# A change to a kernel

A Trainium2 kernel in raw Bass. Each change is traced through the code before it is run; then its result is given, and at the end why.

## The inputs

From the reference program:

~~~python
D_MODEL = 1024
BATCH = 1
SEQ = 256
DEPTH = 2
HEAD_DIM = 64
N_DIFF_HEADS = 4
DIFF_V_DIM = 2 * HEAD_DIM
DIFF_QK = N_DIFF_HEADS * 2 * HEAD_DIM
DIFF_WIDTH = N_DIFF_HEADS * DIFF_V_DIM
N_FOX_HEADS = 8
FOX_WIDTH = N_FOX_HEADS * HEAD_DIM
N_BUCKETS = 32
MAX_DISTANCE = 128
Q_BLOCK = 128
N_KEYS = 128
N_EXPERTS = N_KEYS * N_KEYS
PEER_HEADS = 8
PEER_TOPK = 16
PEER_QDIM = 256
PEER_HALF = PEER_QDIM // 2
TOKEN_BLOCK = 128
EPS = 1e-6
IN_SIZES = (DIFF_QK, DIFF_QK, DIFF_WIDTH, FOX_WIDTH, FOX_WIDTH, FOX_WIDTH, N_FOX_HEADS, D_MODEL, D_MODEL)
IN_WIDTH = sum(IN_SIZES)
CTX_LEN = 256
GRID_W = 64
N_MOD = 9
D_FF = 2816
FNET_GROUPS = 4
FNET_GROUP_DIM = 128
FNET_DIM = FNET_GROUPS * FNET_GROUP_DIM
NA_HEADS = 8
NA_HEAD_DIM = 64
NA_DIM = NA_HEADS * NA_HEAD_DIM
NA_KH = 8
NA_KW = 16
AB_IN_DIM = FNET_DIM + 3 * NA_DIM
AB_OUT_DIM = FNET_DIM + NA_DIM
MLA_HEADS = 8
MLA_NOPE = 128
MLA_ROPE = 64
MLA_V = 128
MLA_Q_RANK = 384
MLA_KV_RANK = 128
ROPE_BASE = 10000.0
def setup_inputs(seed=0):
    out = dict(first_inputs(seed))
    for name, value in second_inputs(seed + 1).items():
        if name != "x":
            out[name + "_2"] = value
    return out
def setup_inputs(seed=0):
    import zlib
    import numpy as np
    out = dict(_drawn_inputs(seed))
    spreads = {}
    factors = {'b_forget': 2.676,
     'diff_subln_g': 4.432,
     'norm2_g': 6.366,
     'final_norm_g': 2.815,
     'norm_g_2': 8.0,
     'ab_rpb_2': 8.0,
     'mla_g_q_2': 8.0,
     'mla_g_kv_2': 26.296,
     'final_g_2': 7.883}
    for name, (base, spread) in spreads.items():
        noise = np.random.default_rng([zlib.crc32(name.encode()), seed]).standard_normal(out[name].shape)
        drawn = base * np.exp(spread * noise) if base else spread * noise
        out[name] = __import__('jax').numpy.asarray(drawn.astype(out[name].dtype))
    for name, factor in factors.items():
        out[name] = (out[name] * factor).astype(out[name].dtype)
    return out
~~~

## The kernel

This version passes the check below. Parts that the changes do not touch are left out, as marked.

~~~python
import math
from contextlib import ExitStack
import numpy as np
import concourse.bass as bass
from concourse import mybir
F32 = mybir.dt.float32
F32R = mybir.dt.float32r
U32 = mybir.dt.uint32
ALU = mybir.AluOpType
ACT = mybir.ActivationFunctionType
AX = mybir.AxisListType.X
P = 128
D = 1024
KD = D // P
S = 256
NB = S // P
# ... lines 17 to 19 left out
NH = 8
# ... lines 21 to 45 left out
for _L in range(DEPTH):
    PLAN += [(f"{n}{_L}", f"{n}{_L}", c, False) for n, c in (
        ("vv", 8), ("dq", 4), ("dk", 4), ("fq", 4), ("fk", 4), ("gt", 16), ("mo", 8), ("ou", 8), ("wq", 16))]
# ... lines 49 to 103 left out
    for L in range(DEPTH):
        last = [-1] * (PR + 2)
# ... lines 106 to 117 left out
        return False
    if Q == QUADS - 1:
        return s % 2 == 0
    if L == 0:
        return s != 1 if Q < QUADS // 2 and Q % 2 == 0 else s % 2 == 0
    return s % 2 == 0 if Q < QUADS // 2 or Q % 2 == 0 else s == 2
def pe_sums(L, p):
    return sum(on_pe(0, i) for i in range(PAIRS * L)) + sum(on_pe(L, i) for i in range(p))
def dve_sums(L, p):
    return PAIRS * L + p - pe_sums(L, p)
def route_at(b, h):
    return PH * b + h
def scored_at(b, h):
    return 2 * b + h if h < EARLY_HEADS else 2 * h + b
def program(nc, io, place):
    with ExitStack() as ctx:
        sem = lambda name: ctx.enter_context(nc.semaphore(name))
        def sb(stack, name, shape, dt=F32):
            return stack.enter_context(nc.sbuf_tensor(name, shape, dt))
        bank = [ctx.enter_context(nc.psum_tensor(f"bank{i}", [P, 512], F32)) for i in range(8)]
        first, raw_before, split_before, order = {}, {}, {}, []
        n_raw = n_split = 0
        for name, src, n, split in PLAN:
            first[name], raw_before[name], split_before[name] = len(order), n_raw, n_split
            for t in range(n):
# ... lines 143 to 148 stand in the diff
        unit_done = sem("unit_done")
        n_sq, n_tok, n_tr, n_eva, n_evd, t_ready = (sem(n) for n in (
            "norm_squares", "norm_scaled", "norm_transposed", "norm_evac_low", "norm_evac_high", "t_ready"))
        pj_ev, v_eva, v_evd = sem("proj_evac"), sem("v_evac_act"), sem("v_evac_dve")
        ff_mm, fg_d, fg_a, cum_mm, cT_ev = (sem(n) for n in (
            "forget_mm", "forget_dve", "forget_act", "cumsum_mm", "cumsum_evac"))
        lam_d, lam_a = sem("lambda_dve"), sem("lambda_act")
        ada_full = [sem(f"ada_full{i}") for i in range(4)]
        silu_done, ada_used, mod_d = sem("cond_silu"), sem("ada_used"), sem("mods_dve")
        a_lg, a_mt, a_ex, a_rc, a_wt, a_tr, a_cp, a_pv, a_out = (sem(n) for n in (
            "att_logits", "att_max", "att_exp", "att_recip", "att_weights", "att_transposed", "att_copied",
            "att_values", "att_out"))
        ds_sq, ds_r, ds_n, ds_tr, dT_ev = (sem(n) for n in (
            "subln_squares", "subln_rstd", "subln_scaled", "subln_transposed", "subln_evac"))
        sig_done, mg_d, ou_first, xo = sem("gate_sigmoid"), sem("merge_dve"), sem("out_first_block"), sem("x_after_attention")
        c_rows = sem("forget_rows")
        vv_first, wq_half, wq_half_ev = sem("v_first_block"), sem("query_first_block"), sem("query_first_block_evac")
        wq_ev, sc_mm, sc_ev = sem("query_evac"), sem("scores_mm"), sem("scores_evac")
        rt, rt_fin, rt_exp, idx_ready = sem("route_dve"), sem("route_gates"), sem("route_exp"), sem("idx_ready")
        pair_full = [sem(f"pair_full{i}") for i in range(PR + 2)]
        dots_done, gelu_done, w_done, dg_done, vp_done, vd_done, xg = (sem(n) for n in (
            "dots_done", "gelu_done", "weights_done", "diag_done", "sums_pe", "sums_dve", "x_after_peer"))
        c_sq, c_st, c_rs, c_ap, c_hd = (sem(n) for n in (
            "ctx_squares", "ctx_stat", "ctx_rstd", "ctx_applied", "ctx_h"))
        c_sg, c_gt, c_f, c_res = (sem(n) for n in ("ctx_sigmoid", "ctx_gated", "ctx_f", "ctx_residual"))
        ab_ev, ab_v, ab_f1, ab_f1c, ab_f2, ab_y = (sem(n) for n in (
            "ab_evac", "ab_v_evac", "fft_channels", "fft_channels_evac", "fft_tokens", "fft_evac"))
        kv_ev, kv_d = sem("ctx_kv_evac"), sem("ctx_kv_normed")
        warm_src = sem("idle_matmul_source")
# ... lines 178 to 184 left out
        hT = sb(ctx, "hT", [P, KD, S])
# ... lines 186 to 194 left out
        qkT = sb(block1, "qkT", [P, 24, S])
        xc = sb(block1, "xc", [P, KD, S])
        x = sb(block1, "x", [P, NB, D])
        one = {n: sb(block1, n + "_sb", list(io[n].shape)) for n in (
            "norm1_g", "norm2_g", "final_norm_g", "subln_g", "lam", "keysT", "iota16")}
        biases = sb(block1, "biases", [P, 2 * D])
        one["relb"] = biases[:, 0:4 * S].rearrange("p (h t) -> p h t", t=S)
        one["causal"] = biases[:, 4 * S:5 * S]
        one["tri"] = biases[:, 5 * S:7 * S].rearrange("p (b t) -> p b t", t=S)
        one["w_ff"] = biases[:, 1792:1920].rearrange("p (l k h) -> p l k h", l=DEPTH, k=KD)
        fg = biases[:, 1920:1984].rearrange("p (a t) -> p a t", a=4)
        one["b_forget"] = biases[:, 1984:2000].rearrange("p (l h) -> p l h", l=DEPTH)
# ... lines 207 to 238 left out
        sc0 = qkT[:, 16:24, :].rearrange("p h (two n) -> p h two n", two=2)
# ... lines 240 to 242 left out
        cT = oneh[0:NH, :, :, :].rearrange("p a b c -> p (a b c)")[:, 0:S]
        f_c = qkT
        x_warm, tdft_tile = qkT[:, 23, :], keep["tdft"][:, 0, 0, :]
# ... lines 246 to 256 left out
        def mm_unit(pe, name, t, out, act_T):
            w = slot(pe, name, t)
            for k in range(KD):
                last = pe.matmul(out, w[:, k * P:(k + 1) * P], act_T[:, k, :], start=(k == 0), stop=(k == KD - 1))
            last.then_inc(unit_done, 1)
# ... lines 262 to 268 left out
        def att_copy(act, J, nt, tb0):
# ... lines 270 to 272 left out
            act.activation(pt[:, J % 2, 0:nt * P], bank[tb0 + J % 2][:, 0:nt * P], ACT.Copy).then_inc(a_cp, 1)
# ... lines 274 to 295 left out
                src = pr[:, J % 2, cols] if biased else bank[lb + J % 2][:, cols]
                last = act.activation(pr[:, J % 2, cols], src, ACT.Exp, bias=stat[:, J % 2, m:m + 1],
                                      scale=-1.0 if biased else 1.0, accum_out=stat[:, J % 2, 4 + m:5 + m])
            last.then_inc(a_ex, 1)
        def att_weights(dve, J, g, nk, mix=None):
            dve.wait_ge(a_ex, J + 1)
            rc = stat[:, J % 2, 8:8 + g]
            dve.reciprocal(rc, stat[:, J % 2, 4:4 + g]).then_inc(a_rc, 1)
            dve.wait_ge(a_rc, 2 * J + 1)
            p0 = pr[:, J % 2, 0:nk]
            p1 = pr[:, J % 2, nk:2 * nk] if g == 2 else None
            if mix is not None:
                dve.tensor_scalar(p1, p1, rc[:, 1:2], mix, ALU.mult, ALU.mult).then_inc(a_rc, 1)
                dve.wait_ge(a_rc, 2 * J + 2)
                dve.scalar_tensor_tensor(out=p0, in0=p0, scalar=rc[:, 0:1], in1=p1, op0=ALU.mult,
                                         op1=ALU.add).then_inc(a_wt, 1)
            elif g == 2:
                dve.tensor_scalar(p0, p0, rc[:, 0:1], None, ALU.mult).then_inc(a_rc, 1)
                dve.tensor_scalar(p1, p1, rc[:, 1:2], None, ALU.mult).then_inc(a_wt, 1)
            else:
                dve.sem_inc(a_rc, 1)
                dve.tensor_scalar(p0, p0, rc[:, 0:1], None, ALU.mult).then_inc(a_wt, 1)
        def sync(sp):
            for b in range(NB):
                sp.dma_start(x[:, b, :], io["x"][:, b, :]).then_inc(x_in[b], 16)
            for u, (row, split, value) in enumerate(order):
# ... lines 322 to 328 stand in the diff
                if u >= RING:
# ... lines 330 to 336 stand in the diff
            if i == PR:
                return att[:, :, :, :].rearrange("p a b c -> p (a b c)")
            return biases[:, :] if L else ctxKV[:, :]
        def spare_read(eng, i):
            p = last_in(0, i)
            if on_pe(0, p):
                eng.wait_ge(vp_done, pe_sums(0, p) + 1)
            else:
                eng.wait_ge(vd_done, dve_sums(0, p) + 1)
        def gpsimd(pool):
            for L in range(DEPTH):
                if L:
                    pool.wait_ge(xg, 4 * L)
                else:
                    for b in range(NB):
                        pool.wait_ge(x_in[b], 16)
                for i, (layer, t, _) in enumerate(ADA[L]):
                    u = ADA_AT[L] + i
                    if i >= 4:
                        pool.wait_ge(ada_used, ada_products(u - 3))
                    pool.dma_start(ada_w[u % 4], io["ada"][layer * NMOD * KD + t]).then_inc(ada_full[u % 4], 16)
                for p in range(PAIRS):
                    N, b = PAIRS * L + p, p // SLOTS
                    if p % TOPK == 0:
                        pool.wait_ge(idx_ready, 16 * L + p // TOPK + 1)
                    place_, _, before = PLACES[N]
                    if before < 0 and place_ >= PR - 1:
                        pool.wait_ge(unit_done, used(f"ou{L}", 7))
                    if before >= 0:
                        if on_pe(L, before):
                            pool.wait_ge(vp_done, pe_sums(L, before) + 1)
                        else:
                            pool.wait_ge(vd_done, dve_sums(L, before) + 1)
                    pool.indirect_dma_start(
                        out=pair_at(L, place_), out_offset=None, in_=io[f"expert_uv{L}"],
                        in_offset=bass.IndirectOffsetOnAxis(ap=idx[:, b, p % SLOTS:p % SLOTS + 1], axis=0)
                    ).then_inc(pair_full[place_], 16)
            late_loads(pool)
        def pair_rows(eng, L, p, v):
            place_, turn, _ = PLACES[PAIRS * L + p]
            eng.wait_ge(pair_full[place_], 16 * turn)
            return pair_at(L, place_)[:, v * D:(v + 1) * D]
        def pe_transposes(pe, z, b):
            if z % 2:
                pe.wait_ge(xo, 4 * (z // 2) + 2 * b + 2)
            else:
                pe.wait_ge(n_tok, z + b + 1)
            src = x[:, b, :] if z % 2 else n_place(z, b)
            for c in range(2):
                for k in range(4):
                    last = pe.transpose(bank[n_bank(z, b) + c][:, k * P:(k + 1) * P],
                                        src[:, (c * 4 + k) * P:(c * 4 + k + 1) * P], ident[:])
                last.then_inc(n_tr, 1)
# ... lines 390 to 403 stand in the diff
            return 2 * hp if m else 20 + hp
        def pe_filler(pe, L, f):
            name, t = (f"fq{L}", f) if f < 4 else (f"fk{L}", f - 4) if f < 8 else (f"gt{L}", f - 8)
            if f >= 2:
                pe.wait_ge(pj_ev, 32 * L + 8 + f - 1)
            if f == 3:
                pe.wait_ge(cT_ev, L + 1)
            mm_unit(pe, name, t, bank[6 + f % 2][:, 0:S], hT)
        def pe_logits1(pe, L, n):
            J = JOBS1[L] + n
            b = n // 4 % 2
            nk = (b + 1) * P
            if J >= 2:
                pe.wait_ge(a_ex, J - 1)
            if n < 8:
                hh = n % 4
                if n == 0:
                    pe.wait_ge(pj_ev, 32 * L + 8)
                    pe.wait_ge(fg_d, 6 * L + 2)
                for m in range(2):
                    last = pe.matmul(bank[J % 2][:, m * nk:(m + 1) * nk], qkT[:, 2 * hh + m, b * P:(b + 1) * P],
                                     qkT[:, 16 + hh, 0:nk], start=True, stop=True)
            else:
                hp = n % 4
                pe.wait_ge(pj_ev, 32 * L + 12 + hp + 1)
                pe.wait_ge(c_rows, 64 * (L + 1))
                for m in range(2):
                    last = pe.matmul(bank[J % 2][:, m * nk:(m + 1) * nk], qkT[:, 8 + 2 * hp + m, b * P:(b + 1) * P],
                                     qkT[:, fox_k(hp, m), 0:nk], start=True, stop=True)
# ... lines 433 to 461 left out
        def pe_scores(pe, L, h, b):
# ... lines 463 to 468 left out
            for c in range(2):
                last = pe.matmul(score_bank(b, h)[:, c * P:(c + 1) * P], qkT[:, 2 * h + c, b * P:(b + 1) * P],
                                 one["keysT"][:, L, c, :], start=True, stop=True)
            last.then_inc(sc_mm, 1)
        def pe_out(pe, L, b, ks):
            for k in ks:
# ... lines 475 to 480 left out
                if b:
                    last.then_inc(unit_done, 1)
            if b == 0:
                last.then_inc(ou_first, 1)
        def pe_query_half(pe, L, t, b):
# ... lines 486 to 496 left out
            for k in range(KD):
                last = pe.matmul(bank[4 + t % 2][:, b * P:(b + 1) * P], w[:, k * P:(k + 1) * P], hT[:, k, b * P:(b + 1) * P],
                                 start=(k == 0), stop=(k == KD - 1))
            last.then_inc(unit_done if b else wq_half, 1)
# ... lines 501 to 517 left out
        def pe_ffn_ctx(pe, F, n_in, n_out):
            for j in range(UPS):
# ... lines 520 to 524 left out
                if j < 44:
                    mm_unit(pe, f"cup{F}", j, bank[2 + 2 * (m % 3) + j % 2][:, 0:S], hT)
                yield
            res = (0, 2, 3)[F]
            for j in range(TAIL):
                if j < 22:
# ... lines 531 to 539 left out
                    last.then_inc(unit_done, 1)
# ... lines 541 to 549 left out
        def pe_ab(pe):
            u, q, y = f_c[:, 0:4, :], f_c[:, 4:12, :], f_c[:, 12:20, :]
            for j in range(AB_STEPS):
                if j < 12:
# ... lines 554 to 557 left out
                    mm_unit(pe, "cabi", j, bank[4 + j % 2][:, 0:S], hT)
# ... lines 559 to 572 left out
                if 0 <= i < 4:
# ... lines 574 to 576 left out
                    for kk in range(2):
                        for b in range(NB):
                            last = pe.matmul(bank[6 + b][:, :], hT[:, 2 * i + kk, b * P:(b + 1) * P],
                                             w[:, kk * 512:(kk + 1) * 512], start=(i == 0 and kk == 0), stop=(i == 3 and kk == 1))
                    last.then_inc(unit_done, 1)
# ... lines 582 to 605 left out
                if 0 <= st < 8:
# ... lines 607 to 610 left out
                    mm_unit(pe, "cabo", st, bank[4 + st % 2][:, 0:S], y)
# ... lines 612 to 623 left out
        def pe_ctx_kv(pe):
            pe.wait_ge(c_hd, 40)
            for t in range(2):
                mm_unit(pe, "ckv", t, bank[4 + t][:, 0:S], hT)
                yield
            pe.wait_ge(kv_ev, 3)
            pe.matmul(bank[6][:, 0:S], ones[:, 2, :], gs[:, 2, :], start=True, stop=True).then_inc(c_st, 1)
            yield
        def pe_ctx(pe, L):
            if L == 0:
                yield from pe_first_norm(pe, 0)
                yield from pe_ffn_ctx(pe, 0, 0, 1)
                yield from pe_ab(pe)
            else:
                yield from pe_first_norm(pe, 2)
                yield from pe_ffn_ctx(pe, 1, 2, 3)
                yield from pe_ffn_ctx(pe, 2, 3, 4)
                yield from pe_ctx_kv(pe)
        def pe_idle(pe, src, n):
            for _ in range(n):
                pe.matmul(bank[7][:, 0:S], src[:, 0:P], src, start=True, stop=True)
        def tensor(pe):
            pe.wait_ge(warm_src, 1)
            pe_idle(pe, x_warm, 16)
            pe.wait_ge(early_in, 48)
            for L in range(DEPTH):
                z = 2 * L
                if L == 0:
# ... lines 652 to 658 stand in the diff
                    if t >= 4:
# ... lines 660 to 671 stand in the diff
                for n in range(17):
                    if n < 16:
                        if n != 8:
                            pe_logits1(pe, L, n)
                        for _ in range(1 if n < 8 or n >= 14 else 2):
                            pe_filler(pe, L, f)
                            f += 1
                        if n == 8:
                            pe_logits1(pe, L, n)
                    else:
                        pe_filler(pe, L, f)
                    if n == 2:
                        pe.wait_ge(fg_d, 6 * L + 6)
                        pe.wait_ge(pj_ev, 32 * L + 8 + f - 1)
                        for b in range(NB):
                            last = pe.matmul(bank[6 + f % 2][0:NH, S:2 * S], fg[:, 3, b * NH:(b + 1) * NH], one["tri"][:, b, :],
                                             start=(b == 0), stop=(b == NB - 1))
                        last.then_inc(cum_mm, 1)
                    if n >= 1:
                        att_weights_pe(pe, JOBS1[L] + n - 1, tiles1(n - 1), 2)
                    if n >= 2:
                        pe_values1(pe, L, n - 2)
                pe_filler(pe, L, 23)
                for b in range(NB):
                    pe.wait_ge(ds_n, 2 * L + b + 1)
                    pe.wait_ge(pj_ev, 32 * L + 31 + b)
# ... lines 698 to 703 left out
                for st in range(KD):
# ... lines 705 to 711 left out
                    last.then_inc(unit_done, 1)
# ... lines 713 to 726 left out
                for h in range(PH):
                    for t in (2 * h, 2 * h + 1):
                        if t < 2 * EARLY_HEADS:
                            pe_query_half(pe, L, t, 1)
                        else:
                            pe.wait_ge(wq_ev, 16 * L + t - 1)
                            mm_unit(pe, f"wq{L}", t, bank[4 + t % 2][:, 0:S], hT)
# ... lines 734 to 757 left out
            pe_idle(pe, tdft_tile, 4)
            pe_transposes(pe, 2 * DEPTH, 1)
            pe_idle(pe, tdft_tile, 3)
# ... lines 761 to 773 left out
        def act_norm_evac(act, z, gain, blocks=range(NB), halves=1):
            for b in blocks:
                for c in range(halves):
                    act.wait_ge(n_tr, 4 * z + 2 * b + c + 1)
                    for k in range(4 * c, 4 * c + 4):
                        last = act.activation(hT[:, k, b * P:(b + 1) * P], bank[n_bank(z, b) + c][:, k % 4 * P:(k % 4 + 1) * P],
                                              ACT.Copy, scale=gain[:, k:k + 1])
                    last.then_inc(n_evd if c else n_eva, 1)
        def act_two_heads(act, dst, bk):
            for m in range(2):
                last = act.activation(dst[:, m, :], bk, ACT.Copy, scale=half[:, m:m + 1])
            return last
        def act_filler(act, L, f):
            bk = bank[6 + f % 2][:, 0:S]
            if f < 4:
                act.wait_ge(unit_done, used(f"fq{L}", f))
                for m in range(2):
                    last = act.activation(qkT[:, 8 + 2 * f + m, :], bk, ACT.Identity, bias=half[:, 3 + m:4 + m],
                                          scale=half[:, m:m + 1])
                last.then_inc(pj_ev, 1)
            elif f < 8:
                act.wait_ge(unit_done, used(f"fk{L}", f - 4))
                for m in range(2):
                    last = act.activation(qkT[:, fox_k(f - 4, m), :], bk, ACT.Identity, bias=half[:, 7 + m:8 + m],
                                          scale=half[:, 5 + m:6 + m])
                last.then_inc(pj_ev, 1)
            else:
                act.wait_ge(unit_done, used(f"gt{L}", f - 8))
                act.activation(gateT[:, f - 8, :], bk, ACT.Copy).then_inc(pj_ev, 1)
# ... lines 803 to 807 left out
        def act_pair(act, L, p):
# ... lines 809 to 815 left out
            act.activation(wts[:, one_], gel[:, one_], ACT.Copy, scale=gates[:, b, p % SLOTS:p % SLOTS + 1]).then_inc(w_done, 1)
            if on_pe(L, p):
# ... lines 818 to 821 left out
                act.activation(dg[:, k % AHEAD, :], ident[:], ACT.Copy, scale=wts[:, one_]).then_inc(dg_done, 1)
# ... lines 823 to 835 left out
        def act_h_ctx(act, n, k):
            L, j = ((0, 0), (0, 1), (0, 2), (1, 0), (1, 1))[n]
            act.wait_ge(c_ap, 8 * n + k + 1)
            act.activation(hT[:, k, :], hT[:, k, :], ACT.Identity, bias=mods[:, L, 3 * j * KD + k, CTX:CTX + 1]
# ... lines 840 to 856 left out
        def act_ffn_ctx(act, F, n_out):
            for j in range(UPS):
                if j % 2 == 0 and j:
                    m = j // 2 - 1
                    act.wait_ge(unit_done, used(f"cup{F}", 2 * m))
# ... lines 862 to 877 left out
        def act_ab_evac(act, t, bk, u, q, kT):
            if t < 4:
                last = act.activation(u[:, t, :], bk, ACT.Copy)
            elif t < 8:
                last = act_two_heads(act, q[:, 2 * (t - 4):2 * (t - 4) + 2, :], bk)
            else:
                last = act.activation(kT[:, t - 8, :], bk, ACT.Copy)
            last.then_inc(ab_ev, 1)
        def act_fft_channels(act, s, g):
# ... lines 887 to 891 left out
            act.activation(pr[:, g % 2, :], bank[g % 2 + (0 if s else 2)][:, :], ACT.Copy).then_inc(ab_f1c, 1)
        def act_ab(act):
            u, q, y = f_c[:, 0:4, :], f_c[:, 4:12, :], f_c[:, 12:20, :]
            for j in range(AB_STEPS):
                t = j - 1
                if 0 <= t < 12:
                    act.wait_ge(unit_done, used("cabi", t))
# ... lines 899 to 904 left out
                if 0 <= g < 4:
                    act.wait_ge(ab_f2, g + 1)
                    act.activation(y[:, g, :], bank[6 + g % 2][:, 0:S], ACT.Copy).then_inc(ab_y, 1)
                if j == 16:
                    act.wait_ge(unit_done, used("cabv", 3))
                    for b in range(NB):
                        act.activation(ctxV[:, b, :], bank[6 + b][:, :], ACT.Copy).then_inc(ab_v, 1)
                for n in ab_jobs(j, 6):
                    J = JOBS_CTX + n
                    act.wait_ge(a_pv, J + 1)
                    act.activation(y[:, 4 + n % 4, n // 4 * P:(n // 4 + 1) * P], bank[4 + J % 2][:, 0:P], ACT.Copy
# ... lines 916 to 923 left out
        def act_ctx_kv(act):
            yield
            act.wait_ge(unit_done, used("ckv", 0))
            act.activation(ckr[:, 0, S:2 * S], bank[4][:, 0:S], ACT.Copy).then_inc(kv_ev, 1)
            yield
            act.wait_ge(unit_done, used("ckv", 1))
            act.activation(ckr[:, 1, S:2 * S], bank[5][:, 0:S], ACT.Copy).then_inc(kv_ev, 1)
# ... lines 931 to 946 left out
            for i in range(2):
                act.dma_start(cond[i], io["cond"][i]).then_inc(cond_in, 16)
        def act_condition(act, L):
            act.wait_ge(cond_in, 32 * (L + 1))
            for i in range(2):
                act.activation(cond[i], cond[i], ACT.Silu).then_inc(silu_done, 1)
        def scalar(act):
            for L in range(DEPTH):
                z = 2 * L
                if L == 0:
                    act.dma_start(keep["half"][:], io["half"]).then_inc(early_in, 16)
                    act.dma_start(keep["ident"][:], io["ident"]).then_inc(early_in, 16)
                    act.dma_start(one["norm1_g"][:], io["norm1_g"]).then_inc(early_in, 16)
                    act.wait_ge(early_in, 48)
                    act.activation(stat[:, 0, 12:13], half[:, 2:3], ACT.Sqrt)
                    act_norm_squares(act, z)
                    act_condition_in(act)
                else:
                    act_norm_squares(act, z, [1])
                act_norm_evac(act, z, one["norm1_g"][:, L], range(min(L, 1), NB))
                if L == 0:
                    act_condition(act, 0)
                for b in range(NB):
                    act.wait_ge(*((unit_done, used(f"vv{L}", 7)) if b else (vv_first, L + 1)))
                    act.activation(v_tok[:, b, 512:1024], bank[4 + 2 * b + 1][:, :], ACT.Copy).then_inc(v_eva, 1)
                for t in range(8):
                    act.wait_ge(unit_done, used(f"dq{L}", t) if t < 4 else used(f"dk{L}", t - 4))
                    if t < 4:
                        act_two_heads(act, qkT[:, 2 * t:2 * t + 2, :], bank[t][:, 0:S]).then_inc(pj_ev, 1)
                    else:
                        act.activation(qkT[:, 16 + t - 4, :], bank[t - 4][:, 0:S], ACT.Copy).then_inc(pj_ev, 1)
                act.wait_ge(lam_d, 6 * L + 3)
                act.activation(lamb[:, 2:4], lamb[:, 0:2], ACT.Exp).then_inc(lam_a, 1)
                act.wait_ge(fg_d, 6 * L + 4)
                act.activation(fg[:, 2, :], fg[:, 1, :], ACT.Exp).then_inc(fg_a, 1)
                f = 0
                for n in range(17):
                    if n < 16:
                        nk = (n // 4 % 2 + 1) * P
                        if n != 8:
                            att_exp(act, JOBS1[L] + n, 2, nk, True)
                        for _ in range(1 if n < 8 or n >= 14 else 2):
                            act_filler(act, L, f)
                            f += 1
                        if n == 8:
                            att_exp(act, JOBS1[L] + n, 2, nk, True)
                        if n == 3:
                            act.wait_ge(cT_ev, L + 1)
                            act.wait_ge(pj_ev, 32 * L + 12)
                            for m in range(2):
                                act.dma_start(qkT[CROW[m]:CROW[m] + 1, 8 + m:16:2, :], cT[m:NH:2, :]).then_inc(c_rows, 16)
                        if n == 7:
                            act.wait_ge(pj_ev, 32 * L + 16)
                            for m in range(2):
                                act.dma_start(qkT[CROW[m] + 1:CROW[m] + 2, fox_k(0, m):fox_k(0, m) + (7 if m else 4):1 + m, :],
                                              cT[m:NH:2, :]).then_inc(c_rows, 16)
                    else:
                        act_filler(act, L, f)
                    if n == 0:
                        act.wait_ge(fg_d, 6 * L + 5)
                        act.activation(fg[:, 1, :], fg[:, 2, :], ACT.Ln).then_inc(fg_a, 1)
                    if n == 2:
                        act.wait_ge(cum_mm, L + 1)
                        act.activation(cT[:, :], bank[6 + f % 2][0:NH, S:2 * S], ACT.Copy).then_inc(cT_ev, 1)
# ... lines 1011 to 1016 left out
                for b in range(NB):
                    act.wait_ge(ds_tr, 2 * L + b + 1)
                    act.activation(dT[:, :, b * P:(b + 1) * P], bank[6 + b][:, :].rearrange("p (h t) -> p h t", h=ND),
                                   ACT.Copy, scale=lamb[:, 6:7]).then_inc(dT_ev, 1)
                act.wait_ge(pj_ev, 32 * L + 32)
# ... lines 1022 to 1025 left out
                act.wait_ge(unit_done, used(f"mo{L}", 7))
                act.dma_start(g2row, io["norm2_rows"][L]).then_inc(row_in, 16)
                act.activation(stat[:, 0, 12:13], half[:, 2:3], ACT.Sqrt)
                act_norm_evac(act, z + 1, one["norm2_g"][:, L], [0])
                act_norm_squares(act, z + 1, [0])
                for t in range(2 * EARLY_HEADS):
# ... lines 1032 to 1035 left out
                    act.activation(qkT[:, t, 0:P], bank[4 + t % 2][:, 0:P], ACT.Copy).then_inc(wq_half_ev, 1)
                    if t == 2:
                        act_norm_evac(act, z + 1, one["norm2_g"][:, L], [1])
                    if t % 2:
                        act_scores(act, L, t // 2, 0)
                for h in range(PH):
                    for t in (2 * h, 2 * h + 1):
                        act.wait_ge(unit_done, used(f"wq{L}", t))
                        cols = slice(P if t < 2 * EARLY_HEADS else 0, S)
                        act.activation(qkT[:, t, cols], bank[4 + t % 2][:, cols], ACT.Copy).then_inc(wq_ev, 1)
# ... lines 1046 to 1080 left out
            act_norm_evac(act, 2 * DEPTH, one["final_norm_g"][:, :], [1])
            act_second(act)
        def act_scores(act, L, h, b):
# ... lines 1084 to 1088 left out
            act.activation((sc0, sc1)[b][:, h, :, :], score_bank(b, h)[:, 0:S].rearrange("p (c n) -> p c n", c=2), ACT.Copy,
# ... lines 1090 to 1096 left out
        def next_gain(L):
            return one["norm1_g"][:, L + 1] if L + 1 < DEPTH else one["final_norm_g"][:, :]
        def dve_norm_evac(dve, z, gain, blocks=range(NB)):
            for b in blocks:
                dve.wait_ge(n_tr, 4 * z + 2 * b + 2)
                dve.tensor_tensor(hT[:, 4:8, b * P:(b + 1) * P], bank[n_bank(z, b) + 1][:, :].rearrange("p (k t) -> p k t", k=4),
# ... lines 1103 to 1203 left out
        def dve_route_third(dve, L, b, h):
# ... lines 1205 to 1212 left out
            dve.tensor_tensor(oneh[:], bf2[:].unsqueeze(3).to_broadcast(full),
                              one["iota16"][:, :].unsqueeze(1).unsqueeze(1).to_broadcast(full), ALU.is_equal).then_inc(rt, 1)
# ... lines 1215 to 1281 left out
        def dve_apply_ctx(dve, n, ks):
            L, j = ((0, 0), (0, 1), (0, 2), (1, 0), (1, 1))[n]
            for k in ks:
                dve.scalar_tensor_tensor(out=hT[:, k, :], in0=xc[:, k, :], scalar=gA[:, L, j, k, CTX:CTX + 1], in1=rs[:, 0, :],
# ... lines 1286 to 1290 left out
        def dve_residual_ctx(dve, R, m):
            L, j, name, t = ((0, 0, "cdn0", last_unit(m)), (0, 1, "cabo", m), (0, 2, "cdn1", last_unit(m)),
                             (1, 0, "cdn2", last_unit(m)))[R]
            dve.wait_ge(unit_done, used(name, t))
# ... lines 1295 to 1306 left out
        def dve_ffn_ctx(dve, F, n_out):
            R = (0, 2, 3)[F]
            for j in range(UPS + TAIL):
                if j % 2 == 0 and 4 <= j <= 46:
# ... lines 1311 to 1314 left out
                    dve.wait_ge(unit_done, used(f"cup{F}", 2 * m + 1))
# ... lines 1316 to 1349 left out
            else:
                yield from dve_first_norm(dve, 2)
                yield from dve_ffn_ctx(dve, 1, 3)
                yield from dve_ffn_ctx(dve, 2, 4)
                yield from dve_ctx_kv(dve)
        def vector(dve):
            dve.memset(x_warm, 0.0).then_inc(warm_src, 1)
            for L in range(DEPTH):
                z = 2 * L
                dve_at[0] = 0
                dve_norm_scale(dve, z, range(min(L, 1), NB))
                if L == 0:
                    dve.wait_ge(early_in, 48)
                dve_norm_evac(dve, z, one["norm1_g"][:, L], range(min(L, 1), NB))
                dve.wait_ge(silu_done, 2 * (L + 1))
                for b in range(NB):
                    dve_ada(dve, L, 5 + 2 * L)
                    dve.wait_ge(*((unit_done, used(f"vv{L}", 7)) if b else (vv_first, L + 1)))
                    dve.tensor_copy(v_tok[:, b, 0:512], bank[4 + 2 * b][:, :]).then_inc(v_evd, 1)
                dve_ada(dve, L, 5)
                dve.wait_ge(const_in, CONSTS)
                lm = one["lam"]
                for i in range(2):
                    dve.tensor_tensor(lprod[:, i, :], lm[:, L, 2 * i, :], lm[:, L, 2 * i + 1, :], ALU.mult).then_inc(lam_d, 1)
                dve.wait_ge(lam_d, 6 * L + 2)
                dve.tensor_reduce(lamb[:, 0:2], lprod, AX, ALU.add).then_inc(lam_d, 1)
# ... lines 1376 to 1382 stand in the diff
                dve.wait_ge(fg_d, 6 * L + 3)
                dve.tensor_tensor(az, az, z_, ALU.min).then_inc(fg_d, 1)
                dve.wait_ge(lam_a, L + 1)
                dve.tensor_tensor(lamb[:, 4:5], lamb[:, 3:4], lamb[:, 2:3], ALU.subtract).then_inc(lam_d, 1)
                dve.wait_ge(lam_d, 6 * L + 4)
                dve.tensor_scalar(lamb[:, 5:6], lamb[:, 4:5], -lam_init(L), None, ALU.add).then_inc(lam_d, 1)
                dve.tensor_scalar(lamb[:, 6:7], one["subln_g"][:, L:L + 1], 1.0 - lam_init(L), None, ALU.mult).then_inc(lam_d, 1)
                dve.wait_ge(lam_d, 6 * L + 6)
                for n in range(18):
                    if n < 16:
                        nk = (n // 4 % 2 + 1) * P
                        if n < 8:
                            att_biased_max(dve, JOBS1[L] + n, 2, nk, one["relb"][:, n % 4, S - nk:S])
                        else:
                            att_biased_max(dve, JOBS1[L] + n, 2, nk, one["causal"][:, S - nk:S])
                        if n == 0:
                            dve.wait_ge(fg_a, 2 * L + 1)
                            dve.tensor_scalar(ez, ez, 1.0, None, ALU.add).then_inc(fg_d, 1)
                        if n == 1:
                            dve.wait_ge(fg_a, 2 * L + 2)
                            dve.scalar_tensor_tensor(out=ls, in0=z_, scalar=0.0, in1=az, op0=ALU.min,
                                                     op1=ALU.subtract).then_inc(fg_d, 1)
                        dve_ada(dve, L, 1)
                        att_weights(dve, JOBS1[L] + n, 2, nk, lamb[:, 5:6] if n < 8 else None)
                    if n >= 2:
                        dve_out1(dve, L, n - 2)
# ... lines 1409 to 1414 left out
                for st in range(KD):
                    bk, other = bank[st % 4], pt[:, st % 2, 0:S]
                    dve.wait_ge(unit_done, used(f"mo{L}", st))
# ... lines 1418 to 1426 left out
                for b in range(NB):
                    if b:
                        dve.wait_ge(unit_done, used(f"ou{L}", 7))
# ... lines 1430 to 1434 left out
                    dve_norm_evac(dve, z + 1, one["norm2_g"][:, L], [b])
# ... lines 1436 to 1461 left out
            dve_norm_evac(dve, 2 * DEPTH, one["final_norm_g"][:, :], [1])
# ... lines 1463 to 1484 left out
        def store(sp):
            for i in (0, 2):
                sp.wait_ge(l_a, i + 1)
                sp.dma_start(io["out"][:, 2 * i:2 * i + 2, :], h2[:, 2 * i:2 * i + 2, :]).then_inc(stored, 16)
            sp.wait_ge(stored, 16 * 4)
# ... lines 1490 to 1507 left out
        def act_lat_square(act, n, k):
# ... lines 1509 to 1512 left out
            act.activation(sqb[:, k % 4, :], hT[:, k, :], ACT.Square).then_inc(l_sq, 1)
        def act_lat_high(act, n, k):
            L, j = NORMS[n]
            if k == 0:
                act.wait_ge(mod_d, 4 if n >= 4 else 3 if n >= 1 else 2)
                act.activation(high[n][:, :, S:SX], mods[:, L, 3 * j * KD:(3 * j + 1) * KD, LAT:LAT + 1].to_broadcast([P, KD, 2]),
                               ACT.Copy).then_inc(l_sh, 1)
            if n:
                act.wait_ge(l_res, 8 * (n - 1) + k + 1)
            act.activation(high[n][:, k, 0:S], hT[:, k, :], ACT.Copy, scale=gA[:, L, j, k, LAT:LAT + 1]).then_inc(l_h, 1)
        def dve_lat_low(dve, n, k):
# ... lines 1524 to 1532 left out
            dve.scalar_tensor_tensor(out=low[n][:, k, 0:S], in0=hT[:, k, :], scalar=gA[:, L, j, k, LAT:LAT + 1],
# ... lines 1534 to 1543 left out
        def dve_residual(dve, R, m):
# ... lines 1545 to 1550 left out
            dve.scalar_tensor_tensor(out=hT[:, m, :], in0=src[:, 0:S],
                                     scalar=mods[:, L, (3 * j + 2) * KD + m, LAT:LAT + 1], in1=hT[:, m, :], op0=ALU.mult,
                                     op1=ALU.add).then_inc(l_res, 1)
        def act_high(act, s):
# ... lines 1555 to 1558 left out
            act.activation(wr[:, s % SPLIT, :], ring[:, u % RING, :], ACT.Copy).then_inc(w_high, 1)
# ... lines 1560 to 1614 left out
        def act_ffn(act, F):
            n, s0 = FFN_NORM[F], S0[F]
            def f_high(m):
                act.wait_ge(l_f, KF * F + m + 1)
                act.activation(fr[:, m, :], ft[:, m % 2, :], ACT.Copy).then_inc(l_fr, 1)
# ... lines 1620 to 1633 left out
            for d in range(23):
                if d == 2:
                    act.activation(stat[:, 0, 12:13], half[:, 2:3], ACT.Sqrt)
                for m in range(KD):
                    if last_unit(m) + 1 == d:
# ... lines 1639 to 1641 left out
                        if F == 3:
                            act.activation(h2[:, m, :], hT[:, m, :], ACT.Copy, scale=late["final_g"][:, m:m + 1]).then_inc(l_fin, 1)
# ... lines 1644 to 1773 left out
        def act_lat_ab(act):
            act_lat_root(act, 1)
            for t in range(16):
# ... lines 1777 to 1779 left out
                if 4 <= t < 8:
# ... lines 1781 to 1783 left out
                    last = act_two_heads(act, lab_q[:, 2 * (t - 4):2 * (t - 4) + 2, :], whole)
# ... lines 1785 to 1788 left out
            for b in range(NB):
                act.wait_ge(ab_vt, b + 1)
                act.activation(lab_v[:, b, :], bank[4 + b][:, :], ACT.Copy).then_inc(ab_v, 1)
            for n in range(18):
# ... lines 1793 to 1796 left out
                if n >= 3 and n % 2:
# ... lines 1798 to 1800 left out
                    act.activation(hr1[:, i % 4, toks], bank[4 + i % 2][:, 0:P], ACT.Copy).then_inc(a_or, 1)
            for g in range(6):
                if g < 4:
                    act_fft_channels(act, 1, g)
                if g >= 2:
                    act.wait_ge(ab_f2, 4 + g - 1)
                    act.activation(yr[:, g - 2, 0:S], bank[6 + g % 2][:, 0:S], ACT.Copy).then_inc(ab_y, 1)
# ... lines 1808 to 1868 left out
        def pe_mla(pe):
# ... lines 1870 to 1893 left out
            for h in range(NH):
# ... lines 1895 to 1897 left out
                last.then_inc(unit_done if h == NH - 1 else m_mm, 1)
# ... lines 1899 to 1906 left out
            for n in range(16 + 3):
                if n < 16:
                    J, hh, b = JOBS_MLA + n, n // 2, n % 2
                    pe.wait_ge(a_ex, J - 1)
                    pe.wait_ge(m_kv, NH)
# ... lines 1912 to 1915 left out
                    if b == 0 and hh + 2 < NH:
# ... lines 1917 to 1922 left out
                if 0 <= n - 2 < 16:
                    J = JOBS_MLA + n - 2
                    if n == 2:
                        pe.wait_ge(m_kv, NH + 1)
# ... lines 1927 to 1934 left out
                if n >= 4 and n % 2 == 0:
# ... lines 1936 to 1941 left out
                    last.then_inc(unit_done if h == NH - 1 else m_mm, 1)
# ... lines 1943 to 1951 left out
        def act_mla(act):
            act_lat_root(act, 4)
            for t in range(5):
# ... lines 1955 to 1965 left out
                if t < 3:
                    act.wait_ge(m_ev, t + 1)
                    act.activation(cqr[:, t, :], cq[:, t, :], ACT.Copy, scale=late["mla_gq"][:, t:t + 1]).then_inc(m_cr, 1)
# ... lines 1969 to 1973 left out
            for h in range(NH):
                act.wait_ge(*((unit_done, used("mkv", 0)) if h == NH - 1 else (m_mm, h + 1)))
                act.activation(qa[:, h, :], bank[h % 4][:, 0:S], ACT.Copy).then_inc(m_kv, 1)
            act.wait_ge(m_mm, NH)
            act.activation(ctok[:, :, :].rearrange("p a r -> p (a r)"), bank[5][:, :], ACT.Copy).then_inc(m_kv, 1)
            for n in range(20):
# ... lines 1980 to 1983 left out
                if 2 <= n < 18:
                    J, hh, b = JOBS_MLA + n - 2, (n - 2) // 2, n % 2
                    act.wait_ge(a_pv, J + 1)
                    if hh >= 2:
                        act.wait_ge(m_mm, NH + hh - 1)
                    act.activation(ov[:, hh % 2, b * P:(b + 1) * P], bank[4 + J % 2][:, 0:P], ACT.Copy).then_inc(a_out, 1)
                if n >= 5 and n % 2:
                    h = (n - 5) // 2
                    act.wait_ge(*((unit_done, used("mkv", 1)) if h == NH - 1 else (m_mm, NH + h + 1)))
                    act.activation(hr1[:, h, 0:S], bank[7][:, 0:S], ACT.Copy).then_inc(a_or, 1)
# ... lines 1994 to 2007 left out
        def dve_mla(dve):
# ... lines 2009 to 2048 left out
            for n in range(20):
                if n < 16:
                    att_plain_max(dve, JOBS_MLA + n, 1, 2 * S)
                    if n % 2 == 0 and n // 2 + 2 < NH:
# ... lines 2053 to 2079 left out
        def act_second(act):
            act.wait_ge(n_evd, 10)
            act.wait_ge(n_eva, 10)
            act.activation(rsx[:, S:SX], keep["cdft"][:, 0:1].to_broadcast([P, 2]), ACT.Copy)
# ... lines 2084 to 2114 left out
        lat_cond_in, lat_ada_used = sem("lat_cond_in"), sem("lat_ada_used")
        lat_ada_full = [sem(f"lat_ada_full{i}") for i in range(3)]
        mod_step = sem("mods_step")
        n_root, n_rstd, ds_root, c_root, l_root, m_root = (sem(n) for n in (
            "norm_root", "norm_rstd", "subln_root", "ctx_root", "lat_root", "mla_root"))
        sp_used, w_high, w_low = sem("split_unit_done"), sem("weights_high"), sem("weights_low")
        l_sq, l_st, l_rs, l_a, l_h, l_l, l_res = (sem(n) for n in (
            "lat_squares", "lat_stat", "lat_rstd", "lat_out", "lat_high", "lat_low", "lat_residual"))
        l_sh, l_shl, l_tg, l_tu, ab_t, ab_qt, ab_vt, m_t = (sem(n) for n in (
            "shift_high", "shift_low", "lat_gate_scaled", "lat_up_scaled", "ab_scaled", "ab_q_shifted", "ab_v_transposed",
            "mla_scaled"))
        l_si, l_f, l_fr, l_fl = (sem(n) for n in ("lat_silu", "lat_f", "lat_f_high", "lat_f_low"))
        m_ev, m_st, m_rs, m_ap, m_q, m_rot, m_r1, m_rp, m_mm, m_kv = (sem(n) for n in (
            "mla_evac", "mla_stat", "mla_rstd", "mla_applied", "mla_q", "mla_rotated", "mla_rope_parts",
            "mla_roped", "mla_kv_mm", "mla_kv"))
        stored, l_fin = sem("stored"), sem("lat_weighted")
        m_lo = sem("mla_out_low")
        a_or, ab_yl, m_cr, m_cl = (sem(n) for n in ("att_out_high", "fft_low", "mla_cq_high", "mla_cq_low"))
# ... lines 2133 to 2157 left out
        with ExitStack() as for_mla:
            qT = sb(for_mla, "qT", [P, 8, 2 * S])
            qa = sb(for_mla, "qa", [P, NH, S])
# ... lines 2161 to 2172 left out
        def _(sp):
            sync(sp)
            store(sp)
# ... lines 2176 to 2197 left out
def _layout(v):
    f = np.float32
    parts = {}
    for L in range(DEPTH):
        w = v["w_in"][L]
        dq, dk, dv, fq, fk, fv = (w[:, i * 512:(i + 1) * 512] for i in range(6))
        for name, a in (("dq", dq), ("dk", dk), ("fq", fq), ("fk", fk), ("gt", w[:, 3080:]), ("wq", v["w_query"][L])):
# ... lines 2205 to 2223 left out
    uk = v["mla_w_uk_2"][0].reshape(P, NH, P).transpose(2, 1, 0).reshape(P, NH * P)
# ... lines 2225 to 2231 left out
    io = {"stream": np.concatenate(list(parts.values()), 0)}
# ... lines 2233 to 2246 left out
        io[n] = _cols(v[n])
# ... lines 2248 to 2250 left out
    io["b_forget"] = np.repeat(v["b_forget"][None], P, 0)
    tri = (np.arange(S)[:, None] <= np.arange(S)[None]).astype(f)
    io["tri"] = tri.reshape(NB, P, S).transpose(1, 0, 2)
    io["w_ff"] = v["w_in"][:, :, 3072:3080].reshape(DEPTH, KD, P, NH).transpose(2, 0, 1, 3)
    io["keysT"] = v["sub_keys"].transpose(3, 0, 1, 2)
    io["iota16"] = np.repeat(np.arange(TOPK, dtype=f)[None], P, 0)
    for L in range(DEPTH):
# ... lines 2258 to 2270 left out
    rp = np.where(inside[None, None, :, None, :], rp, f(NEG)).reshape(NH, NB, P, S)
    rp = rp.transpose(2, 1, 0, 3).reshape(P, NB * NH, S)
# ... lines 2273 to 2296 left out
def kernel(**inputs):
# ... lines 2298 to 2301 left out
    io = {n: nc.dram_tensor("in_" + n, a.shape, F32, kind="ExternalInput").ap() for n, a in arrays.items()}
    io["out"] = nc.dram_tensor("out_0", (P, KD, S), F32, kind="ExternalOutput").ap()
# ... lines 2304 to 2307 left out
~~~

## The check

Each version is built for the chip and then run in the instruction-level simulator with its race detector on. The run must end, and the outputs must be finite and agree with the reference within bounds. A version can fail by a data race, a semaphore race, a deadlock, NaN or inf, wrong values, a read of memory that it has not written, or a refusal by the build. The simulator fills memory that was never written with NaN and refuses most reads of bytes that still belong to an earlier tile.

## Change 1, to the kernel above

~~~diff
--- before.py
+++ after.py
@@ -143,6 +143,7 @@
                 n_raw, n_split = n_raw + (not split), n_split + split
                 order.append((place[src] + t, split, n_split if split else n_raw))
         x_in = [sem(f"x_in{b}") for b in range(NB)]
+        forget_in = sem("forget_weights_in")
         early_in, const_in, row_in, cond_in, late_in, bias_in = (
             sem(n) for n in ("early_in", "const_in", "norm2_row_in", "cond_in", "late_in", "bias_in"))
         slot_full = [sem(f"slot_full{i}") for i in range(RING)]
@@ -322,7 +323,7 @@
                 if u == RING:
                     for name in ("relb", "lam", "w_ff", "b_forget", "tri", "causal", "subln_g", "norm2_g",
                                  "final_norm_g", "keysT", "iota16"):
-                        sp.dma_start(one[name][:], io[name]).then_inc(const_in, 16)
+                        sp.dma_start(one[name][:], io[name]).then_inc(forget_in if name == "w_ff" else const_in, 16)
                     for name in ("ada_b", "norm_g", "ones", "cdft", "tdft", "mla_gkv"):
                         sp.dma_start(keep[name][:], io[name]).then_inc(const_in, 16)
                     sp.dma_start(xc[:], io["ctxT"]).then_inc(const_in, 16)
@@ -330,7 +331,7 @@
                     _, old_split, old_value = order[u - RING]
                     sp.wait_ge(w_low if old_split else unit_done, old_value)
                 sp.dma_start(ring[:, u % RING, :], io["stream"][row]).then_inc(slot_full[u % RING], 16)
-        CONSTS = 16 * 18
+        CONSTS = 16 * 17
         def pair_at(L, i):
             if i < PR:
                 return gring[:, i, :]
@@ -390,14 +391,23 @@
         def pe_normed(pe, z, b):
             pe.wait_ge(n_eva, 2 * z + b + 1)
             pe.wait_ge(n_evd, 2 * z + b + 1)
+        def pe_forget(pe, L, b, k):
+            if k == 0:
+                pe.wait_ge(forget_in, 16)
+            last = pe.matmul(bank[b][:, S:S + NH], hT[:, k, b * P:(b + 1) * P], one["w_ff"][:, L, k, :],
+                             start=(k == 0), stop=(k == KD - 1))
+            if b == 0 and k == KD - 1:
+                last.then_inc(ff_mm, 1)
         def pe_v(pe, L, b, ks):
             for k in ks:
                 w = slot(pe, f"vv{L}", k)
                 for c in range(2):
                     last = pe.matmul(bank[4 + 2 * b + c][:, :], hT[:, k, b * P:(b + 1) * P], w[:, c * 512:(c + 1) * 512],
                                      start=(k == 0), stop=(k == KD - 1))
-                if b:
-                    last.then_inc(unit_done, 1)
+                    if b and c:
+                        last.then_inc(unit_done, 1)
+                    if b:
+                        pe_forget(pe, L, 1 - c, k)
             if b == 0 and KD - 1 in ks:
                 last.then_inc(vv_first, 1)
         def fox_k(hp, m):
@@ -652,7 +662,11 @@
                     pe_transposes(pe, 0, 0)
                     pe_normed(pe, 0, 0)
                 pe_v(pe, L, 0, range(V_EARLY if L else 0, KD))
+                if L:
+                    pe_idle(pe, tdft_tile, 4)
                 pe_transposes(pe, z, 1)
+                if L:
+                    pe_idle(pe, tdft_tile, 3)
                 pe_normed(pe, z, 1)
                 pe_v(pe, L, 1, range(KD))
                 for t in range(8):
@@ -660,12 +674,6 @@
                         pe.wait_ge(pj_ev, 32 * L + t - 3)
                     mm_unit(pe, f"dq{L}" if t < 4 else f"dk{L}", t % 4, bank[t % 4][:, 0:S], hT)
                 pe.wait_ge(const_in, CONSTS)
-                pe.wait_ge(pj_ev, 32 * L + 7)
-                for b in range(NB):
-                    for k in range(KD):
-                        last = pe.matmul(bank[b][:, 0:NH], hT[:, k, b * P:(b + 1) * P], one["w_ff"][:, L, k, :],
-                                         start=(k == 0), stop=(k == KD - 1))
-                last.then_inc(ff_mm, 1)
                 pe.wait_ge(v_eva, 2 * L + 2)
                 pe.wait_ge(v_evd, 2 * L + 2)
                 f = 0
@@ -1376,7 +1384,7 @@
                 dve.wait_ge(ff_mm, L + 1)
                 z_, az, ez, ls = (fg[:, i, :] for i in range(4))
                 for b in range(NB):
-                    dve.tensor_tensor(z_[:, b * NH:(b + 1) * NH], bank[b][:, 0:NH], one["b_forget"][:, L, :],
+                    dve.tensor_tensor(z_[:, b * NH:(b + 1) * NH], bank[b][:, S:S + NH], one["b_forget"][:, L, :],
                                       ALU.add).then_inc(fg_d, 1)
                 dve.wait_ge(fg_d, 6 * L + 2)
                 dve.tensor_scalar(az, z_, -1.0, None, ALU.mult).then_inc(fg_d, 1)
~~~

### Trace

1. Hunks in order.
- A semaphore `forget_in` is added.
- The `w_ff` load increments `forget_in`; the other loads keep `const_in`.
- `CONSTS` goes from 16*18 to 16*17.
- `pe_forget` is new: it writes `bank[b][:, S:S + NH]` and increments `ff_mm`. `pe_v` calls it for b=1.
- Idle matmuls into `bank[7][:, 0:S]` are added around `pe_transposes(z, 1)` when L=1.
- The old forget block goes, with its wait `pj_ev >= 32L+7`.
- DVE reads columns 256:264 of banks 0 and 1 instead of 0:8.

2. Constant count. The first loop has 11 names, one of which now goes to `forget_in`, leaving 10. The keep loop has 6 and `xc` adds 1. That is 17, so 16*17 = 272 is the full count. `forget_in` receives one DMA of 16, and `wait_ge(forget_in, 16)` is its full completion count. The two semaphores count separate transfers.

3. Can the new wait hang? The sync queue issues the constants at `u == RING`, above the `if u >= RING` wait of that trip. The `w_ff` load therefore does not depend on unit RING's consumer. PE waits at b=1, k=0, after only the first RING slots are needed. The lines between are not all printed, but the visible order makes no cycle.

4. Loop of `pe_v(pe, L, 1, range(8))`.
- k=0, c=0: V matmul to bank 6, then `pe_forget(b=1, k=0)` into bank 1 with start.
- k=0, c=1: V matmul to bank 7 with `unit_done`, then `pe_forget(b=0, k=0)` into bank 0 with start.
- k=4: same banks, no start, no stop.
- k=7: bank 6, bank 1 stop, bank 7 with `unit_done`, bank 0 stop with `ff_mm`.

`unit_done` still rises once per k, on the last matmul that reads slot `w`. `ff_mm` rises once per layer, on the final forget matmul. Matmuls complete in program order on TensorE, so the bank 1 group is covered too. DVE waits `ff_mm >= L+1`: 1, then 2.

5. Do open groups clear each other's bits? Banks 0, 1, 6 and 7 hold one open group each, and `start` clears bits only within its own bank. After `pe_v`, dq0 starts in bank 0 and clears the bits there, not the data. The forget sums at 256:264 are complete, and dq/dk write columns 0:256. The values survive.

6. Operands of the forget matmul: `hT[:, k, b*P:(b+1)*P]` for b=0 and b=1. `pe_normed(pe, z, 1)` stands just before the loop, and block 0 was needed by the earlier V pass. At L=1 `w_ff` is still in `biases`, since the spare gather place in that tile waits for `used("ou1", 7)`. The reads are of written data.

7. Idle matmuls at L=1: bank 7, source `tdft_tile`. `tdft` belongs to `const_in`, which PE waited for in layer 0. The V pass for block 0 uses banks 4 and 5; block 1 later opens bank 7 with start. Whether an evacuation still reads bank 7 there depends on `n_bank` and the sums' banks, whose lines are left out. The kernel's tail already places the same 4 and 3 idles around the last transposes.

8. Removed wait `pj_ev >= 32L+7`. It put the forget matmuls behind ACT's evacuations of dq0..dq3 and dk0..dk2. Banks 0 and 1 are last used by t=4 and t=5, evacuated at counts 5 and 6. Hence in the old order, when `ff_mm` rose, PE had finished with banks 0 and 1 and ACT had read them. DVE then had both banks alone until `pe_logits1` n=0, which waits `fg_d >= 6L+2` before writing bank 0.

9. Does anything do that job now? `ff_mm` rises before dq0. PE then runs dq0 in bank 0, dq1 in bank 1, dq2, dq3, dk0 in bank 0 and dk1 in bank 1. Besides the waits for its weight slots, its waits in that loop are `pj_ev` values 32L+1 and up, for t>=4, all posted by ACT. None names `fg_d`. The first PE wait on `fg_d` comes in logits, after all eight units.

10. DVE side, L=0. DVE waits `unit_done` for vv7, copies bank 6, runs `dve_ada(5)`, waits `const_in`, forms the lambda products, waits `ff_mm >= 1`, then reads `bank[0][:, 256:264]` and `bank[1][:, 256:264]`. Every printed wait is met by the end of the V pass or by constants; none is on `pj_ev` or on the units dq0 to dk1. The read may land during dq0, dk0 or dk1, or after them. Nothing orders it.

11. ACT side. After `unit_done` for dq0 (t=0), ACT reads `bank[0][:, 0:S]`; after dk0 it reads the bank again, and bank 1 likewise. ACT's next wait on `fg_d` (6L+4) stands after its t loop. The DVE reads and those ACT reads have no edge either way.

12. Do disjoint columns excuse this? The bytes differ: 0:256 against 256:264. The Trainium skill's page on PSUM says two engines on one bank and 32-partition quadrant collide even at disjoint columns, reads against reads included, and that PSUM should be guarded by bank and quadrant. All accesses here span 128 partitions, so all quadrants are shared. Within the kernel the cumulative sum in `bank[7][0:NH, S:2 * S]` is guarded this way: filler f=3 writes only columns 0:S of bank 7 and still waits `cT_ev`.

13. Remaining places. `bank[b][:, S:S + NH]` is 8 fp32 columns inside one bank and legal for PE writing and DVE reading. DVE takes one PSUM input there, with `b_forget` from SBUF. Logits with nk=256 overwrite columns 256:264 only after `fg_d`. The first fillers use banks 6 and 7, behind `v_eva` and `v_evd`.

14. Weighing. Counts, accumulation flags and values hold together, and no wait cycle appears. The open fault is DVE's read of banks 0 and 1, unordered with PE's dq/dk writes and ACT's evacuations of the same banks, from layer 0 on. The missing ordering holds on every schedule; an actual overlap depends on timing. The forecast is a PSUM bank conflict reported as a data race. The doubt is whether the detector counts disjoint columns of one bank; if it compares only bytes, this version would pass.

Verdict before the run: it fails with a data race (chance of passing: 36 in 100).

### Result

The version failed with a data race.

~~~text
PsumBankConflict: PSUM bank conflict (core 0): DVE READ(bank0) and the earlier PE WRITE(bank0) both use PSUM bank 0, partitions 0-31, and nothing orders them: the earlier instruction is PE instruction #120 and engine DVE is only synchronized with PE instructions through #80.
Prior Instruction I-1579 :  PE Matmult out=[dt.float32@bank0_set:[[512, 128], [1, 256]]] in=[dt.float32@hT_set+1792:[[2048, 128], [1, 256]], dt.float32@ring_set+3968:[[9216, 128], [1, 128]]] start_tensor_calc=False stop_tensor_calc=True tile_size=(128, 128) tile_position=(0, 0)  update:S[unit_done]++1
Current Instruction I-22273 : DVE TensorTensor wait:S[forget_mm]>=1 out=[dt.float32@biases_set+1920:[[2048, 128], [1, 8]]] in=[dt.float32@bank0_set+256:[[512, 128], [1, 8]], dt.float32@biases_set+1984:[[2048, 128], [1, 8]]] op=AluOpType.add  update:S[forget_dve]++1
~~~

## Trying a fix

Steps 9 to 11 found this fault. PE #120, the matmul that updates `unit_done`, writes `bank0` columns 0:256; DVE's TensorTensor reads from column 256 after `forget_mm` alone, synchronized through PE #80. DVE needs `pj_ev` at 32L+6, which covers dk0 and dk1 in both banks.

~~~diff
--- before.py
+++ after.py
@@ -1383,4 +1383,5 @@
                 dve.tensor_reduce(lamb[:, 0:2], lprod, AX, ALU.add).then_inc(lam_d, 1)
                 dve.wait_ge(ff_mm, L + 1)
+                dve.wait_ge(pj_ev, 32 * L + 6)
                 z_, az, ez, ls = (fg[:, i, :] for i in range(4))
                 for b in range(NB):
~~~

Count 32L+6 follows ACT's read of dk1, and through `unit_done` also PE's last projection writes to banks 0 and 1. Logits still wait for `fg_d` at 6L+2. ACT reaches that count before its waits on `lam_d` and `fg_d`, so no printed cycle appears. The remaining risk is a second conflict from the earlier forget writes or the idle matmuls on bank 7, where left-out readers decide; the kernel's tail makes it unlikely. Chance of passing: 85 in 100.

The patched version passed the check.

The run confirms that the count 32L+6 on `pj_ev` orders DVE's reads of banks 0 and 1, and the check reported no second fault; the patched version was not run on a chip. The patch cures the fault. It gives up the overlap of these reads with dq0 to dk1, but keeps the forget matmuls inside the V pass. The read of bank 0 alone would need only 32L+5. No other printed place needs mending.

## Why change 1 failed

The deciding rule, from the message and the Trainium skill's page on PSUM, is that two engines on one bank and 32-partition quadrant must be ordered even at disjoint columns. In the kernel before the change, `pe.wait_ge(pj_ev, 32 * L + 7)` before the forget matmuls put `ff_mm` after all writes of dq/dk and all ACT reads in banks 0 and 1.

On a chip (not run), an overlap in time would raise `PSUM_COLLISION` and could corrupt the read, by the same page.

The trace in hindsight. The forecast was right. Steps 8 to 10 decided it, and they hold.

The result settles the doubt of step 14: the checker does count disjoint columns of one bank. The ACT side in step 11 is the same gap against a second engine; no message shows it, and the wait on `pj_ev` closes it too, because ACT raises that count after its reads of banks 0 and 1. Step 3 rested partly on unprinted lines; the message's row of 9216 gives nine slots, enough for the eight `vv` units. Step 7 left bank 7 open because `n_bank` is not printed; the patched version keeps those idle matmuls and passes.

To carry over. When a matmul group and its semaphore are moved earlier, list what the removed wait ordered, then check every later user of that PSUM bank and quadrant on another engine against the consumer's read, whatever columns each touches.
